# A change to a kernel

A Trainium2 kernel in Tile for eight cores. Each change is traced through the code before it is run; then its result is given, and at the end why.

## The inputs

From the reference program:

~~~python
D_MODEL = 1024
BATCH = 1
SEQ = 2048
DEPTH = 1
GRID_W = 64
CTX_LEN = 256
N_FOURIER_GROUPS = 4
FOURIER_GROUP_DIM = 128
FOURIER_WIDTH = N_FOURIER_GROUPS * FOURIER_GROUP_DIM
NA_HEADS = 8
HEAD_DIM = 64
NA_WIDTH = NA_HEADS * HEAD_DIM
IN_WIDTH = FOURIER_WIDTH + 3 * NA_WIDTH
WIN_ROWS = 8
WIN_COLS = 16
N_BRANCHES = 2
D_FF = 4 * D_MODEL
ROPE_THETA = 10000.0
NORM_EPS = 1e-6
N_MOD = 6
kernel_name = "hybrid_fourier_natten_dit_block"
_drawn_inputs = setup_float32
def setup_float32(seed: int = 0) -> dict:
    key = jax.random.key(0)
    ks = jax.random.split(key, 20)
    nrm = lambda k, shape, s: jax.random.normal(k, shape, jnp.float32) * s
    return {
        "x": nrm(ks[0], (BATCH, SEQ, D_MODEL), 1.0),
        "c": nrm(ks[1], (BATCH, D_MODEL), 1.0),
        "ctx": nrm(ks[2], (BATCH, CTX_LEN, D_MODEL), 1.0),
        "c_ctx": nrm(ks[3], (D_MODEL,), 1.0),
        "w_ada": nrm(ks[4], (DEPTH, D_MODEL, N_MOD * D_MODEL), D_MODEL ** -0.5),
        "b_ada": nrm(ks[5], (DEPTH, N_MOD * D_MODEL), 0.02),
        "norm1_g": 1.0 + nrm(ks[6], (DEPTH, D_MODEL), 0.02),
        "norm2_g": 1.0 + nrm(ks[7], (DEPTH, D_MODEL), 0.02),
        "w_in": nrm(ks[8], (DEPTH, D_MODEL, IN_WIDTH), D_MODEL ** -0.5),
        "q_norm_g": 1.0 + nrm(ks[9], (DEPTH, HEAD_DIM), 0.02),
        "k_norm_g": 1.0 + nrm(ks[10], (DEPTH, HEAD_DIM), 0.02),
        "rpb": nrm(ks[11], (DEPTH, NA_HEADS, 2 * WIN_ROWS - 1, 2 * WIN_COLS - 1), 0.1),
        "w_branch_gate": nrm(ks[12], (DEPTH, D_MODEL, N_BRANCHES * D_MODEL), D_MODEL ** -0.5),
        "w_fourier_out": nrm(ks[13], (DEPTH, FOURIER_WIDTH, D_MODEL), FOURIER_WIDTH ** -0.5),
        "w_attn_out": nrm(ks[14], (DEPTH, NA_WIDTH, D_MODEL), NA_WIDTH ** -0.5),
        "w_out": nrm(ks[15], (DEPTH, D_MODEL, D_MODEL), D_MODEL ** -0.5),
        "w_mlp1": nrm(ks[16], (DEPTH, D_MODEL, D_FF), D_MODEL ** -0.5),
        "w_mlp2": nrm(ks[17], (DEPTH, D_FF, D_MODEL), D_FF ** -0.5),
    }
def setup_float32(seed=0):
    import zlib
    import numpy as np
    out = dict(_drawn_inputs(seed))
    spreads = {}
    factors = {'norm1_g': 8.0, 'norm2_g': 3.38, 'q_norm_g': 8.0, 'k_norm_g': 8.0, 'rpb': 8.0}
    for name, (base, spread) in spreads.items():
        noise = np.random.default_rng([zlib.crc32(name.encode()), seed]).standard_normal(out[name].shape)
        drawn = base * np.exp(spread * noise) if base else spread * noise
        out[name] = __import__('jax').numpy.asarray(drawn.astype(out[name].dtype))
    for name, factor in factors.items():
        out[name] = (out[name] * factor).astype(out[name].dtype)
    return out
def setup_inputs():
    return {k: jnp.asarray(v).astype(jnp.bfloat16) for k, v in setup_float32(0).items()}
~~~

## The kernel

This version passes the check below. Parts that the changes do not touch are left out, as marked.

~~~python
import numpy as np
import concourse.bass as bass
from concourse import mybir
BF = mybir.dt.bfloat16
F16 = mybir.dt.float16
F32 = mybir.dt.float32
ALU = mybir.AluOpType
AF = mybir.ActivationFunctionType
KB = 1024
GROUPS = [list(range(8))]
ENGINES = {getattr(mybir.EngineType, e) for e in ("PE", "SP", "Pool", "DVE", "Activation")}
def input_shard_spec():
    eight = ("core_a", "core_b", "hbm")
    return {
        "ctx": (None, eight, None),
        "rpb": (None, eight, None, None),
        "w_ada": (None, eight, None),
        "c": (None, eight),
        "c_ctx": (eight,),
    }
def _tables():
    p = np.arange(128)
    ident = np.eye(128, dtype=np.float16)
    block = (p[:, None] // 16 == p[None, :] // 16).astype(np.float16)
    d = np.arange(128)[:, None]
    rt = np.concatenate(
        [np.cos(2 * np.pi * d * np.arange(65)[None] / 128), np.sin(2 * np.pi * d * np.arange(1, 64)[None] / 128)], 1
    ) / 16.0
    ones = np.ones((128, 128), np.float16)
    q, key = p, np.arange(64)
    c = q % 64
    a = q // 64
    cs = np.clip(c - 8, 0, 48)
    col_ok = (key[None] >= cs[:, None]) & (key[None] < cs[:, None] + 16)
    colmask = np.where(col_ok, 0.0, -30000.0)
    rho = np.arange(9)
    row_ok = (rho[None] >= a[:, None]) & (rho[None] < a[:, None] + 8)
    inner = np.where(row_ok[:, :, None] & col_ok[:, None, :], 0.0, -30000.0).reshape(128, 576)
    consts = np.concatenate([ident, block, rt, ones], 1).astype(np.float16)
    masks = np.concatenate([colmask, inner], 1).astype(np.float16)
    loc = 2 * p[:, None] + np.arange(2)[None]
    n = (loc // 128 * 1024 + loc % 128)[:, None, :] + 128 * np.arange(8)[None, :, None]
    k = 128 * np.arange(8)[:, None] + np.arange(128)[None]
    ang = 2 * np.pi * ((n[None, :, :, :, None] * k[:, None, None, None, :]) % 2048) / 2048
    cs_t = (np.stack([np.cos(ang), np.sin(ang)], 4) / 32.0).reshape(8, 128, 4096).astype(np.float16)
    i = p % 16
    freq = 10000.0 ** (-(2.0 * i) / 32.0)
    rope = np.zeros((8, 128, 2, 68), np.float16)
    for r in range(8):
        ang = freq[:, None] * np.concatenate([2 * r + np.array([0, 1, 16, 17]), np.arange(64)])[None]
        rope[r, :, 0], rope[r, :, 1] = np.cos(ang), np.sin(ang)
    flip = np.zeros((128, 128), np.float16)
    flip[p, a * 64 + 63 - c] = 1.0
    return consts, masks, cs_t, rope, flip
def kernel(tc, ins, outs):
    nc = tc.nc
    consts_np, masks_np, cs_np, rope_np, flip_np = _tables()
    t_consts = nc.inline_tensor(consts_np, name="t_consts")
    t_masks = nc.inline_tensor(masks_np, name="t_masks")
    t_cs = nc.inline_tensor(cs_np, name="t_cs")
    t_rope = nc.inline_tensor(rope_np, name="t_rope")
    t_flip = nc.inline_tensor(flip_np, name="t_flip")
    w_in = ins["w_in"][0].rearrange("(k p) n -> p k n", p=128)
    w_gate = ins["w_branch_gate"][0].rearrange("(k p) n -> p k n", p=128)
    w_fo = ins["w_fourier_out"][0].rearrange("(k p) n -> p k n", p=128)
    w_ao = ins["w_attn_out"][0].rearrange("(k p) n -> p k n", p=128)
    w_out = ins["w_out"][0].rearrange("(k p) n -> p k n", p=128)
    w_1 = ins["w_mlp1"][0].rearrange("(k p) n -> p k n", p=128)
    w_2 = ins["w_mlp2"][0].rearrange("(k p) n -> p k n", p=128)
    w_ada = ins["w_ada"][0]
    b_ada = ins["b_ada"]
    out = outs[0][0].rearrange("(t r p) n -> p r t n", r=8, t=2)
    with (
        tc.sbuf_pool(name="sb", bufs=1) as pool,
        tc.psum_pool(name="ps", bufs=1) as pp,
        tc.tile_pool(name="dr", bufs=1, space=bass.MemoryType.DRAM) as dpool,
        tc.manual_schedule(engines=ENGINES),
    ):
        cnt = [0]
        def S(name, shape, dt, off):
            cnt[0] += 1
            return pool.tile(shape, dt, name=f"{name}_{cnt[0]}", offset=int(off * KB))
        def mm(shape, dt=F32):
            return pp.tile(shape, dt, name="mm", tag="mm", bufs=3)
        def big(shape, dt=F32):
            return pp.tile(shape, dt, name="big", tag="big", bufs=2)
        def aux(shape, dt=F32):
            return pp.tile(shape, dt, name="aux", tag="aux", bufs=1)
        def after(inst, other, why):
            tc.add_manual_dep(
                inst.ins, other.ins.name,
                mybir.DependencyInfo(mybir.DependencyClass.Sync, mybir.DependencyReason.DATA), reason=why,
            )
        chain = []
        def load(dst, src, behind=None):
            d = nc.sync.dma_start(out=dst, in_=src)
            if behind is not None:
                after(d, behind, "the exchange goes first")
            elif len(chain) >= 2:
                after(d, chain[-2], "short DMA queue")
            chain.append(d)
            return d
        xt = S("xt", [128, 2, 1024], BF, 160)
        hxT = S("hxT", [128, 8, 288], F16, 164)
        qT = S("qT", [128, 8, 256], F16, 168.5)
        kT = S("kT", [128, 8, 288], F16, 172.5)
        vtok = S("vtok", [128, 18, 64], F16, 177)
        vT = S("vT", [64, 8, 32], F16, 179.5)
        th = S("th", [128, 16, 256], F16, 181.5)
        cst = S("cst", [128, 512], F16, 189.5)
        ident, block, rtab, ones = (cst[:, 128 * i : 128 * i + 128] for i in range(4))
        msk = S("msk", [128, 640], F16, 190.5)
        colmask, inner = msk[:, 0:64], msk[:, 64:640]
        yrecv = S("yrecv", [128, 2, 8, 64], F16, 59)
        pall = S("pall", [128, 8, 2, 512], F16, 112)
        sm = 62.0
        ad1 = S("ad1", [128, 32], F32, sm)
        ad1all = S("ad1all", [128, 16, 2], F32, sm + 0.125)
        ad2 = S("ad2", [128, 32], F32, sm + 0.25)
        ad2all = S("ad2all", [128, 4, 8], F32, sm + 0.375)
        ad1in = S("ad1in", [128, 9, 32], F32, 76)
        ad2in = S("ad2in", [128, 9, 32], F32, 57)
        sT = S("sT", [128, 2], F16, sm + 0.5)
        gn = S("gn", [128, 64], F32, sm + 0.8125)
        gqk = S("gqk", [128, 16], F32, sm + 0.625)
        modA = S("modA", [128, 16], F32, sm + 0.6875)
        st = S("st", [128, 16], F32, sm + 0.75)
        cT = S("cT", [128, 2], BF, sm + 1.125)
        cE = S("cE", [128, 2], F32, sm + 1.1875)
        epsb = S("epsb", [128, 2], F32, sm + 1.25)
        nmx = S("nmx", [128, 16], F32, sm + 1.3125)
        rsum = S("rsum", [128, 32], F32, sm + 1.375)
        gn_r = S("gn_r", [64, 128], BF, sm + 1.5)
        gq_r = S("gq_r", [8, 16], BF, sm + 1.75)
        wad1 = S("wad1", [128, 2048], BF, 64)
        nc.sync.dma_start(out=wad1[:], in_=w_ada[:, 0:2048])
        nc.scalar.dma_start(out=cT[:, 0:1], in_=ins["c"][0].rearrange("(p k) -> p k", k=1))
        nc.scalar.dma_start(out=cT[:, 1:2], in_=ins["c_ctx"].rearrange("(p k) -> p k", k=1))
        nc.scalar.preload_act_table_set("natural_log_exp_and_others")
        pid = nc.sync.partition_id()
        nc.sync.dma_start(out=xt[:, 0], in_=ins["x"][0][bass.ds(pid * 128, 128)])
        nc.sync.dma_start(out=xt[:, 1], in_=ins["x"][0][bass.ds(pid * 128 + 1024, 128)])
        ct = S("ct", [32, 1024], BF, 128)
        rp = S("rp", [15, 128], BF, 56)
        rps = S("rps", [15, 31], BF, 56.25)
        nc.scalar.dma_start(out=ct[:], in_=ins["ctx"][0])
        nc.gpsimd.dma_start(out=gq_r[0:4], in_=ins["q_norm_g"][0].rearrange("(j i) -> j i", j=4))
        nc.gpsimd.dma_start(out=gq_r[4:8], in_=ins["k_norm_g"][0].rearrange("(j i) -> j i", j=4))
        nc.gpsimd.dma_start(out=gn_r[0:8], in_=ins["norm1_g"][0].rearrange("(r c) -> r c", r=8))
        nc.gpsimd.dma_start(out=gn_r[8:16], in_=ins["norm2_g"][0].rearrange("(r c) -> r c", r=8))
        nc.gpsimd.dma_start(out=gn_r[16:64], in_=b_ada[0].rearrange("(r c) -> r c", r=48))
        win = {}
        for idx, g in enumerate((2, 1, 3, 0)):
            win[g] = S("win", [128, 8, 512], BF, 8 * idx)
        nc.sync.dma_start(out=cst[:], in_=t_consts[:, :])
        chain.append(nc.sync.dma_start(out=win[2][:, 4:6], in_=w_in[:, 4:6, 1024:1536]))
        zero = S("zero", [128, 512], F16, 150)
        nc.vector.memset(zero[:], 0.0)
        pk = [big([128, 2, 512]) for _ in range(2)]
        warmed = [0]
        def warm(n):
            for _ in range(n):
                j = warmed[0] % 4
                nc.tensor.matmul(
                    pk[j // 2][:, j % 2], lhsT=zero[:, 0:128], rhs=zero[:], start=warmed[0] < 4, stop=False
                )
                warmed[0] += 1
        warm(9)
        nc.vector.memset(epsb[:, 0:1], 1e-6)
        nc.vector.memset(epsb[:, 1:2], 64e-6)
        with tc.collective(
            replica_groups=GROUPS,
            shared_outs=[ad1in[:, 0:8], ad2in[:, 0:8], kT[0:64], vtok[:, 0:16], vT[:], qT[0:64], pall[:], yrecv[:]],
            sems=8,
        ) as cc:
            s_ad1, s_ad2, s_k, s_q, s_v, s_c, s_p, s_y = cc.sems
            nc.scalar.activation(out=cE[:], in_=cT[:], func=AF.Exp, scale=-1.0)
            nc.vector.tensor_scalar(out=cE[:], in0=cE[:], scalar1=1.0, scalar2=None, op0=ALU.add)
            nc.vector.reciprocal(out=cE[:], in_=cE[:])
            nc.vector.tensor_tensor(out=sT[:], in0=cE[:], in1=cT[:], op=ALU.mult)
            sq = S("sq", [128, 1024], F16, 130)
            sqx = S("sqx", [128, 1024], F16, 136)
            xh = S("xh", [128, 2, 1024], F16, 132)
            ch = S("ch", [32, 1024], F16, 138)
            def mean(c, src, out_):
                nc.vector.tensor_tensor_reduce(
                    out=out_, in0=src, in1=src, scale=1.0 / 1024, scalar=1e-6, op0=ALU.mult, op1=ALU.add, accum_out=c
                )
            def half(c, src, pn):
                nc.scalar.activation(
                    out=sq[0:pn, 0:512], in_=src[:, 512:1024], func=AF.Square, scale=1.0 / 32,
                    accum_out=st[0:pn, 3 + c : 4 + c],
                )
                mean(st[0:pn, c : c + 1], src[:, 0:512], sqx[0:pn, 0:512])
            def log(c, pn, more):
                nc.scalar.activation(out=st[0:pn, c : c + 1], in_=st[0:pn, c : c + 1], func=AF.Ln, bias=more)
            def root(c, pn):
                nc.scalar.activation(out=st[0:pn, c : c + 1], in_=st[0:pn, c : c + 1], func=AF.Exp, scale=-0.5)
            half(2, ct, 32)
            grep = S("grep", [8, 8, 16], BF, 61)
            nc.vector.tensor_copy(grep[:], gq_r[:].unsqueeze(1).to_broadcast([8, 8, 16]))
            pa = aux([128, 32])
# ... lines 203 to 206 left out
            ad1_ready = nc.vector.tensor_copy(ad1[:], pa[:])
            n = cc.remote_dma_broadcast_einops(ad1in[:, 0:8], ad1[:], remote_sem=s_ad1, repeat="R p f -> S p R f")
            cc.wait_inc(s_ad1, n, acquire=[ad1in[:, 0:8]])
            half(0, xt[:, 0], 128)
            log(2, 32, st[0:32, 5:6])
# ... lines 212 to 218 left out
            for t in range(2):
                w = 512 if t else 1024
                nc.vector.tensor_scalar(
                    out=xh[:, t, 0:w], in0=xt[:, t, 0:w], scalar1=st[:, t : t + 1], scalar2=None, op0=ALU.mult
                )
            load(win[2][:, 6:8], w_in[:, 6:8, 1024:1536], behind=ad1_ready)
            chain.append(nc.sync.dma_start(out=win[2][:, 0:4], in_=w_in[:, 0:4, 1024:1536]))
            rope = S("rope", [128, 2, 68], F16, 157)
            nc.sync.dma_start(out=rope[:], in_=t_rope[bass.ds(pid, 1)][0])
            nc.gpsimd.dma_start(out=rps[:], in_=ins["rpb"][0, 0])
            load(win[1][:], w_in[:, :, 512:1024])
            load(win[3][:], w_in[:, :, 1536:2048])
            rpd = dpool.tile([15, 128], BF, name="rpd")
            nc.gpsimd.memset(rp[:], 0.0)
            nc.gpsimd.tensor_copy(rp[:, 48:79], rps[:])
            nc.gpsimd.memset(kT[64:128], 0.0)
            nc.gpsimd.memset(qT[64:128], 0.0)
            nc.sync.dma_start(out=rpd[:], in_=rp[:])
            load(win[0][:], w_in[:, :, 0:512])
            flip = S("flip", [128, 128], F16, 56.5)
            nc.sync.dma_start(out=flip[:], in_=t_flip[:, :])
            nc.sync.dma_start(out=msk[:], in_=t_masks[:, :])
            tbf = S("tbf", [128, 14, 64], BF, 158)
            for a in range(2):
                src = bass.AP(rpd[:].tensor, rpd[:].offset + (1 - a) * 128, [[1, 64], [128, 14], [1, 64]])
                nc.sync.dma_start(out=tbf[64 * a : 64 * a + 64], in_=src)
            wg = [S("wg", [128, 8, 512], BF, off) for off in (64, 72, 80, 88)]
            load(wg[0][:], w_gate[:, :, 0:512])
            pg = aux([128, 72])
            warm(4)
            nc.tensor.matmul(pg[:, 0:64], lhsT=gn_r[:], rhs=ident[0:64, 0:64], start=True, stop=True)
            nc.tensor.matmul(
                pg[:, 64:72], lhsT=grep[:].rearrange("p a b -> p (a b)"), rhs=ident[0:8, 0:8], start=True, stop=True
            )
            warm(2)
            wperm, tabs = {}, {}
            for g, off in ((2, 32), (1, 40)):
                wperm[g] = S("wperm", [128, 8, 4, 8, 16], BF, off)
            def permute(g, ks, copy=nc.vector.tensor_copy):
                for k in ks:
                    copy(
                        wperm[g][:, k].rearrange("p j h i -> p h j i"),
                        win[g][:, k].rearrange("p (h j i) -> p h j i", h=8, j=4),
                    )
            nc.scalar.copy(
                ad1in[:, 8].rearrange("p (m c) -> p m c", c=2), pg[:, 16:32].unsqueeze(2).to_broadcast([128, 16, 2])
            )
            nc.scalar.copy(gn[:], pg[:, 0:64])
# ... lines 267 to 289 left out
            def context(k0, k1):
                nc.vector.tensor_tensor(
                    out=hc[:, k0:k1], in0=pc[:, k0:k1],
                    in1=modA[:, 8 + k0 : 8 + k1].unsqueeze(2).to_broadcast([128, k1 - k0, 32]), op=ALU.mult
                )
                nc.vector.tensor_tensor(
                    out=hxT[:, k0:k1, 256:288], in0=hc[:, k0:k1],
                    in1=shf[:, k0:k1, 1:2].to_broadcast([128, k1 - k0, 32]), op=ALU.add
                )
            def token(k):
                out_ = hxT[:, k, 0:256]
                if k < 4:
                    nc.vector.tensor_scalar(
                        out=out_, in0=px[0][:, k], scalar1=modA[:, k : k + 1], scalar2=shf[:, k, 0:1],
                        op0=ALU.mult, op1=ALU.add,
                    )
                else:
                    nc.scalar.activation(
                        out=out_, in_=px[1][:, k - 4], func=AF.Identity, scale=modA[:, k : k + 1],
                        bias=shf[:, k, 0:1],
                    )
# ... lines 311 to 323 left out
            def tables(w, a):
                if a == 0:
                    tabs[w] = S("T0", [128, 4, 256], F16, 48 + 4 * w), S("T1", [128, 4, 256], F16, 50 + 4 * w)
                T0, T1 = tabs[w]
                for T, jj, src, neg in ((T0, 0, 0, 0), (T0, 1, 1, 1), (T1, 0, 1, 0), (T1, 1, 0, 0)):
                    j = 2 * a + jj
                    if a:
                        angle = rope[:, src, 4:68].unsqueeze(1).to_broadcast([128, 4, 64])
                    else:
                        angle = rope[:, src, 0:4].unsqueeze(2).to_broadcast([128, 4, 64])
                    o = T[:, j].rearrange("p (r c) -> p r c", r=4)
                    gain = gqk[:, 8 * neg + 4 * w + j : 8 * neg + 4 * w + j + 1]
                    if w:
                        nc.scalar.activation(out=o, in_=angle, func=AF.Copy, scale=gain)
                    else:
                        nc.gpsimd.tensor_scalar(out=o, in0=angle, scalar1=gain, scalar2=None, op0=ALU.mult)
            tables(1, 0)
            tables(0, 0)
            tables(0, 1)
            wad2 = S("wad2", [128, 4096], BF, 104)
            csb = S("csb", [128, 8, 2, 2, 128], F16, 96)
            vr = S("vr", [128, 2, 512], F16, 150)
            vrc = S("vrc", [128, 4, 32], F16, 152)
            def project_v(t):
                ps = mm([128, 512])
                for k in range(8):
                    nc.tensor.matmul(
                        ps[:], lhsT=hxT[:, k, 128 * t : 128 * t + 128], rhs=win[3][:, k], start=k == 0, stop=k == 7
                    )
                nc.scalar.copy(vr[:, t], ps[:])
                if t:
                    n = cc.remote_dma_broadcast_einops(
                        vtok[:, 0:16].rearrange("p (t r) d -> p t r d", t=2), vr[:], remote_sem=s_v,
                        rearrange="R p t (S d) -> S p t R d",
                    )
                    cc.wait_inc(s_v, n, acquire=[vtok[:, 0:16]])
            def project_vc():
                ps = mm([128, 4, 32])
                for j in range(4):
                    for k in range(8):
# ... lines 364 to 366 left out
                        )
                nc.scalar.copy(vrc[:], ps[:])
                n = cc.remote_dma_broadcast_einops(vT[:], vrc[:], remote_sem=s_c, rearrange=pat)
                cc.wait_inc(s_c, n, acquire=[vT[:]])
                load(wg[1][:], w_gate[:, :, 512:1024], behind=cc.last_trigger)
                load(csb[:].rearrange("p a b c d -> p (a b c d)"), t_cs[bass.ds(pid, 1)][0])
            def project(w, g):
                nt = 288 if w else 256
                raw = S("raw", [128, 4, nt], F16, 128 if w else 130.5)
                sqk = S("sqk", [128, 4, nt], BF, 133 if w else 135.5)
# ... lines 377 to 401 left out
            def rotate(w, raw, sqk, nt):
# ... lines 403 to 426 left out
                if w:
                    n = cc.remote_dma_broadcast_einops(kT[0:64], rv, remote_sem=s_k, rearrange=pat)
                    cc.wait_inc(s_k, n, acquire=[kT[0:64]])
                else:
                    n = cc.remote_dma_broadcast_einops(qT[0:64], rv, remote_sem=s_q, rearrange=pat)
                    cc.wait_inc(s_q, n, acquire=[qT[0:64]])
            fT = S("fT", [128, 4, 256], F16, 152.5)
            def four(g):
                ps = mm([128, 256])
                for k in range(8):
                    nc.tensor.matmul(
                        ps[:], lhsT=win[0][:, k, 128 * g : 128 * g + 128], rhs=hxT[:, k, 0:256],
                        start=k == 0, stop=k == 7,
                    )
                nc.scalar.copy(fT[:, g], ps[:])
            def gate(m):
                ps = mm([128, 256])
                for k in range(8):
                    nc.tensor.matmul(
                        ps[:], lhsT=wg[m // 4][:, k, 128 * (m % 4) : 128 * (m % 4) + 128], rhs=hxT[:, k, 0:256],
                        start=k == 0, stop=k == 7,
                    )
                nc.scalar.activation(out=th[:, m], in_=ps[:], func=AF.Tanh, scale=0.5)
# ... lines 450 to 489 left out
            def geom(t):
                edge = t in bE
                return edge, 768 if edge else 832, min(max(t - 2, 0), 12)
            def score(t):
# ... lines 494 to 504 left out
                if not edge:
# ... lines 506 to 508 left out
                    )
                nc.tensor.matmul(ps[:, 512:768], lhsT=qs, rhs=kT[:, :, 256:288], start=True, stop=True)
                sc = S("sc", [128, 832], F32, 8 + 3.5 * (t % 2))
                nc.vector.tensor_tensor_reduce(
                    out=sc[:, 0:nk], in0=ps[:, 0:nk], in1=bias[:, 0:nk], scale=-1.0, scalar=3.0e38, op0=ALU.add,
                    op1=ALU.min, accum_out=nmx[:, t : t + 1],
                )
                live[t] = sc
            def weigh(t):
                edge, nk, b0 = geom(t)
                sc = live[t]
                pr = prs[t % 2]
                nc.scalar.activation(
                    out=pr[:, 0:nk], in_=sc[:, 0:nk], func=AF.Exp, scale=-1.0, bias=nmx[:, t : t + 1],
                    accum_out=rsum[:, t : t + 1],
                )
                live[t] = pr
# ... lines 526 to 528 left out
            score(1)
            pq = S("pq", [128, 2, 512], F16, 155)
            for t in range(2):
                ps = mm([128, 4, 128])
                for g in range(4):
                    nc.tensor.matmul(
                        ps[:, g], lhsT=fT[:, g].rearrange("p (m e) -> p e m", e=2)[:, t], rhs=rtab,
                        start=True, stop=True,
                    )
                copy = nc.vector.tensor_copy if t else nc.scalar.copy
                copy(pq[:, t, 0:260].rearrange("p (g l) -> p g l", g=4), ps[:, :, 0:65])
                copy(pq[:, t, 260:512].rearrange("p (g l) -> p g l", g=4), ps[:, :, 65:128])
            n = cc.remote_dma_broadcast_einops(pall[:], pq[:], remote_sem=s_p, repeat="R p a f -> S p R a f")
            cc.wait_inc(s_p, n, acquire=[pall[:]])
            p_sent = cc.last_trigger
            weigh(0)
            weigh(1)
            pv = aux([128, 2, 64], F16)
            for u in range(2):
                nc.tensor.transpose(
                    pv[:, u], vT[:, 4 * u : 4 * u + 4].rearrange("d r t -> d (r t)"), ident[0:64, 0:64]
                )
            nc.vector.tensor_copy(vtok[:, 16:18], pv[:])
            load(wg[2][:], w_gate[:, :, 1024:1536], behind=p_sent)
            load(wad2[:], w_ada[:, 2048:6144])
            load(wg[3][:], w_gate[:, :, 1536:2048])
            fo = S("fo", [128, 4, 1024], BF, 128)
            load(fo[:], w_fo)
            ao = S("ao", [128, 4, 1024], BF, 136)
            load(ao[:], w_ao)
            wo = S("wo", [128, 8, 1024], BF, 144)
            for h in range(2):
                load(wo[:, :, 512 * h : 512 * h + 512], w_out[:, :, 512 * h : 512 * h + 512])
            def flip_p(t):
                edge, nk, b0 = geom(t)
                pr = live[t]
                pt = mm([128, 7, 128], F16)
                nu = 6 if edge else 7
                for u in range(nu):
                    nc.tensor.transpose(pt[:, u], pr[:, 128 * u : 128 * u + 128], ident)
                pT = S("pT", [128, 7, 128], F16, 19.5 + 1.75 * (t % 2))
                nc.vector.tensor_copy(pT[:, 0:nu], pt[:, 0:nu])
                nc.vector.reciprocal(out=rsum[:, 16 + t : 17 + t], in_=rsum[:, t : t + 1])
                live[t] = pT
            def values(t):
                edge, nk, b0 = geom(t)
                pT = live.pop(t)
                units = [b0, b0 + 1, b0 + 2, b0 + 3, 16, 17] + ([] if edge else [b0 + 4])
                if t % 8 == 0:
                    live["y"] = aux([128, 8, 64])
                pys = live["y"]
                for u, vi in enumerate(units):
                    nc.tensor.matmul(
                        pys[:, t % 8], lhsT=pT[:, u], rhs=vtok[:, vi], start=u == 0, stop=u == len(units) - 1
                    )
                nc.vector.tensor_scalar(
                    out=yout[:, t], in0=pys[:, t % 8], scalar1=rsum[:, 16 + t : 17 + t], scalar2=None, op0=ALU.mult
                )
            gate(0)
            gate(1)
            eo = [S("eo", [128, 512], F16, 29 + e) for e in range(2)]
            yfT = S("yfT", [128, 4, 256], F16, 32)
            def seq(e):
                ps = mm([128, 512])
                for h, (c0, c1) in enumerate(((0, 260), (260, 512))):
                    for r in range(8):
                        nc.tensor.matmul(
                            ps[:, c0:c1], lhsT=csb[:, r, e, h], rhs=pall[:, r, e, c0:c1], start=r == 0, stop=r == 7
                        )
                nc.scalar.copy(eo[e][:], ps[:])
            def spread(t):
                ab = S("ab", [128, 512], F16, 34 + t)
                nc.gpsimd.tensor_tensor(
                    out=ab[:], in0=eo[0][:], in1=eo[1][:], op=ALU.subtract if t else ALU.add
                )
                A = ab[:, 0:260].rearrange("p (g l) -> p g l", g=4)
                B = ab[:, 260:512].rearrange("p (g l) -> p g l", g=4)
                yf = S("yf", [128, 4, 128], F16, 36 + t)
                nc.gpsimd.tensor_copy(yf[:, :, 0:65:64], A[:, :, 0:65:64])
                nc.gpsimd.tensor_tensor(out=yf[:, :, 1:64], in0=A[:, :, 1:64], in1=B, op=ALU.subtract)
                full = yf[:]
                rev = bass.AP(full.tensor, full.offset + 127, [full.ap[0], [128, 4], [-1, 63]])
                nc.gpsimd.tensor_tensor(out=rev, in0=A[:, :, 1:64], in1=B, op=ALU.add)
                return yf
            def flip_y(t, yf):
                pt = mm([128, 4, 128], F16)
                for g in range(4):
                    nc.tensor.transpose(pt[:, g], yf[:, g], ident)
                nc.scalar.copy(yfT[:, :, 128 * t : 128 * t + 128], pt[:])
            uf = S("uf", [128, 8, 256], F16, 40)
            def merge_f(m):
                ps = mm([128, 256])
                for k in range(4):
                    nc.tensor.matmul(
                        ps[:], lhsT=fo[:, k, 128 * m : 128 * m + 128], rhs=yfT[:, k], start=k == 0, stop=k == 3
                    )
                nc.vector.scalar_tensor_tensor(
                    out=uf[:, m], in0=th[:, m], scalar=1.0, in1=ps[:], op0=ALU.add, op1=ALU.mult
                )
            gb = S("gb", [128, 2, 1024], F16, 48)
            gd = dpool.tile([16, 128], F16, name="gd")
            gcol = S("gcol", [128, 16], F16, 44)
            grow = S("grow", [16, 128], F16, 44.25)
            def gains():
                ps = mm([128, 128])
                nc.tensor.matmul(ps[0:16], lhsT=gcol[:], rhs=ident, start=True, stop=True)
                nc.scalar.copy(grow[:], ps[0:16])
                nc.gpsimd.dma_start(out=gd[:], in_=grow[:])
                nc.gpsimd.dma_start(
                    out=gb[:].rearrange("p w f -> p (w f)"), in_=bass.AP(gd[:].tensor, gd[:].offset, [[0, 128], [1, 2048]])
                )
            mod2 = S("mod2", [128, 8], F32, 61.5)
            def finish_ada():
                nc.vector.tensor_reduce(
                    out=ad2all[:].rearrange("p m k -> p (m k)"), in_=ad2in[:].rearrange("p r f -> p f r"),
                    axis=mybir.AxisListType.X, op=ALU.add,
                )
                nc.vector.scalar_tensor_tensor(
                    out=mod2[:], in0=ad2all[:, 2], scalar=1.0, in1=gn[:, 8:16], op0=ALU.add, op1=ALU.mult
                )
                for w, (col, f) in enumerate(((0, 0.5), (3, 1.0))):
                    nc.gpsimd.tensor_scalar(
                        out=gcol[:, 8 * w : 8 * w + 8], in0=ad2all[:, col], scalar1=f, scalar2=None, op0=ALU.mult
                    )
            def ada2():
                pa = mm([128, 32])
                for m in range(32):
                    nc.tensor.matmul(
                        pa[:, m : m + 1], lhsT=wad2[:, 128 * m : 128 * m + 128], rhs=sT[:, 0:1], start=True, stop=True
                    )
                nc.vector.tensor_copy(ad2[:], pa[:])
                nc.vector.tensor_copy(ad2in[:, 8], gn[:, 32:64])
                n = cc.remote_dma_broadcast_einops(ad2in[:, 0:8], ad2[:], remote_sem=s_ad2, repeat="R p f -> S p R f")
                cc.wait_inc(s_ad2, n, acquire=[ad2in[:, 0:8]])
            fill = {t: [] for t in range(16)}
            for m, t in enumerate((0, 1, 2, 3, 4, 7, 8, 9, 10, 11, 12, 13, 14)):
                fill[t].append(lambda m=m: gate(m + 2))
            yfs = {}
            fill[5].append(lambda: seq(0))
            fill[6].append(lambda: seq(1))
            fill[7].append(ada2)
            fill[8].append(lambda: yfs.update({0: spread(0), 1: spread(1)}))
            fill[10].append(finish_ada)
            fill[11].append(lambda: flip_y(0, yfs[0]))
            fill[12] += [lambda: flip_y(1, yfs[1]), gains]
            fill[14] += [lambda: merge_f(0), lambda: flip_p(15)]
            fill[15] += [lambda: merge_f(1), lambda: merge_f(2)]
            for t in range(16):
                if t < 15:
                    flip_p(t)
                for f in fill[t]:
                    f()
                if t < 14:
                    score(t + 2)
                    weigh(t + 2)
                values(t)
            n = cc.remote_dma_broadcast_einops(
                yrecv[:], yout[:], remote_sem=s_y, rearrange="R p (a S) f -> S p a R f"
            )
            cc.wait_inc(s_y, n, acquire=[yrecv[:]])
            y_sent = cc.last_trigger
            w1, w2 = [], {}
            for g in range(8):
                w1.append(S("w1", [128, 8, 512], BF, (64, 72, 96, 112, 120, 80, 104, 88)[g]))
                load(w1[g][:], w_1[:, :, 512 * g : 512 * g + 512], behind=y_sent if g == 2 else None)
            gate(15)
            nc.scalar.preload_act_table_set("natural_log_exp_and_others")
# ... lines 696 to 698 left out
            for t in range(2):
                pt = mm([128, 4, 128], F16)
                for g in range(4):
                    nc.tensor.transpose(
# ... lines 703 to 726 left out
        def hidden(m, t0, t1):
            nt = t1 - t0
            ps = mm([128, nt])
            for k in range(8):
                nc.tensor.matmul(
                    ps[:], lhsT=w1[m // 4][:, k, 128 * (m % 4) : 128 * (m % 4) + 128], rhs=h2T[:, k, t0:t1],
                    start=k == 0, stop=k == 7,
                )
            rl = S("rl", [128, 256], BF, 186.5 + 0.5 * (m % 2))
            nc.scalar.activation(out=rl[:, 0:nt], in_=ps[:], func=AF.Relu)
            nc.vector.tensor_tensor(out=aT[m // 8][:, m % 8, t0:t1], in0=rl[:, 0:nt], in1=rl[:, 0:nt], op=ALU.mult)
        def wout(t, c0, c1, slot, first=None, square=True):
            ps = big([128, c1 - c0])
            for k in range(8):
# ... lines 741 to 748 left out
            if square:
                squares(t, c0, c1, slot)
        def squares(t, c0, c1, slot):
            nc.scalar.activation(
                out=S("sq2", [128, c1 - c0], F16, 176.5 + 2 * t + c0 / 512)[:], in_=x2[:, t, c0:c1], func=AF.Square,
                scale=1.0 / 32, accum_out=st[:, 3 + slot : 4 + slot],
            )
        def partial(t):
            c = 3 + 3 * t
            nc.vector.scalar_tensor_tensor(
                out=st[:, c : c + 1], in0=st[:, c : c + 1], scalar=1e-6, in1=st[:, c + 1 : c + 2], op0=ALU.add,
                op1=ALU.add,
            )
        def norm(t):
            c = 3 + 3 * t
            r_ = st[:, 10 + t : 11 + t]
            nc.scalar.activation(out=r_, in_=st[:, c + 2 : c + 3], func=AF.Ln, bias=st[:, c : c + 1])
            nc.scalar.activation(out=r_, in_=r_, func=AF.Exp, scale=-0.5)
        xh2 = [S("xh2", [128, 1024], F16, 182.5 + 2 * t) for t in range(2)]
        def scaled(t):
            nc.vector.tensor_scalar(
                out=xh2[t][:], in0=x2[:, t], scalar1=st[:, 10 + t : 11 + t], scalar2=None, op0=ALU.mult
            )
        def flip_x(t):
            pt = [mm([128, 4, 128], F16) for _ in range(2)]
            for k in range(8):
                nc.tensor.transpose(pt[k // 4][:, k % 4], xh2[t][:, 128 * k : 128 * k + 128], ident)
            return pt
        def shift(t, pt, ks):
            for k in ks:
                out_ = h2T[:, k, 128 * t : 128 * t + 128]
# ... lines 780 to 802 left out
        def flip_a(t):
            for g in range(2):
                pt = mm([128, 4, 128], BF)
                for u in range(4):
                    nc.tensor.transpose(pt[:, u], toks[t, g][:, 128 * u : 128 * u + 128], identb)
                nc.vector.tensor_copy(aT[0][:, 4 * g : 4 * g + 4, 128 * t : 128 * t + 128], pt[:])
# ... lines 809 to 828 left out
        def second():
            pb = flip_x(1)
            shift(1, pb, (4, 0, 5, 1, 6, 2, 7, 3))
# ... lines 832 to 842 left out
        with tc.collective(replica_groups=GROUPS, shared_outs=[o[:] for o in orecv], sems=9) as cc:
            stores = {}
            order = {0: (), 1: (0,), 2: (1,), 3: (2,), 4: (3,), 5: (4, 5), 6: (), 7: (), 8: (6, 8)}
            for q, (h, c0, c1, t) in enumerate(pieces):
# ... lines 847 to 858 left out
                n = cc.remote_dma_broadcast_einops(got, ob[:], remote_sem=cc.sems[q], repeat="R p f -> S p R f")
                cc.wait_inc(cc.sems[q], n, acquire=[got])
                stores[q] = (t, slice(512 * h + c0 // 256 * 256, 512 * h + c0 // 256 * 256 + 256))
                for u in order[q]:
# ... lines 863 to 865 left out
~~~

## The check

Each version is built for the chip and then run in the instruction-level simulator with its race detector on. The run must end, and the outputs must be finite and agree with the reference within bounds. A version can fail by a data race, a semaphore race, a deadlock, NaN or inf, wrong values, a read of memory that it has not written, or a refusal by the build. The simulator fills memory that was never written with NaN and refuses most reads of bytes that still belong to an earlier tile. Tile gives a tile its slot at its first write; tiles of one tag take their slots in the order in which the code first writes them, while other ready work may be reordered; a deadlock over slots is found when the kernel is built.

## Change 1, to the kernel above

~~~diff
--- before.py
+++ after.py
@@ -23,9 +23,8 @@
     ident = np.eye(128, dtype=np.float16)
     block = (p[:, None] // 16 == p[None, :] // 16).astype(np.float16)
     d = np.arange(128)[:, None]
-    rt = np.concatenate(
-        [np.cos(2 * np.pi * d * np.arange(65)[None] / 128), np.sin(2 * np.pi * d * np.arange(1, 64)[None] / 128)], 1
-    ) / 16.0
+    seg = [np.cos(2 * np.pi * d * np.arange(65)[None] / 128), np.sin(2 * np.pi * d * np.arange(1, 64)[None] / 128)]
+    rt = np.concatenate(seg, 1) / 16.0
     ones = np.ones((128, 128), np.float16)
     q, key = p, np.arange(64)
     c = q % 64
@@ -40,9 +39,12 @@
     masks = np.concatenate([colmask, inner], 1).astype(np.float16)
     loc = 2 * p[:, None] + np.arange(2)[None]
     n = (loc // 128 * 1024 + loc % 128)[:, None, :] + 128 * np.arange(8)[None, :, None]
-    k = 128 * np.arange(8)[:, None] + np.arange(128)[None]
+    span = np.stack([8 * np.arange(8), 120 - 8 * np.arange(8)], 1)
+    k = 128 * np.arange(4)[None, :, None, None] + span[:, None, :, None] + np.arange(9)[None, None, None]
+    k = k.reshape(8, 72)
     ang = 2 * np.pi * ((n[None, :, :, :, None] * k[:, None, None, None, :]) % 2048) / 2048
-    cs_t = (np.stack([np.cos(ang), np.sin(ang)], 4) / 32.0).reshape(8, 128, 4096).astype(np.float16)
+    cs_t = np.stack([np.cos(ang), np.sin(ang)], 4) / 32.0
+    cs_t = cs_t.transpose(0, 1, 3, 2, 4, 5).reshape(8, 128, 2304).astype(np.float16)
     i = p % 16
     freq = 10000.0 ** (-(2.0 * i) / 32.0)
     rope = np.zeros((8, 128, 2, 68), np.float16)
@@ -62,7 +64,7 @@
     t_flip = nc.inline_tensor(flip_np, name="t_flip")
     w_in = ins["w_in"][0].rearrange("(k p) n -> p k n", p=128)
     w_gate = ins["w_branch_gate"][0].rearrange("(k p) n -> p k n", p=128)
-    w_fo = ins["w_fourier_out"][0].rearrange("(k p) n -> p k n", p=128)
+    w_fo = ins["w_fourier_out"][0]
     w_ao = ins["w_attn_out"][0].rearrange("(k p) n -> p k n", p=128)
     w_out = ins["w_out"][0].rearrange("(k p) n -> p k n", p=128)
     w_1 = ins["w_mlp1"][0].rearrange("(k p) n -> p k n", p=128)
@@ -105,12 +107,13 @@
         qT = S("qT", [128, 8, 256], F16, 168.5)
         kT = S("kT", [128, 8, 288], F16, 172.5)
         vtok = S("vtok", [128, 18, 64], F16, 177)
-        vT = S("vT", [64, 8, 32], F16, 179.5)
+        vT = S("vT", [64, 8, 32], F16, 58.25)
         th = S("th", [128, 16, 256], F16, 181.5)
         cst = S("cst", [128, 512], F16, 189.5)
         ident, block, rtab, ones = (cst[:, 128 * i : 128 * i + 128] for i in range(4))
         msk = S("msk", [128, 640], F16, 190.5)
         colmask, inner = msk[:, 0:64], msk[:, 64:640]
+        yfr = S("yfr", [128, 8, 2, 4, 2, 8], F16, 179.5)
         yrecv = S("yrecv", [128, 2, 8, 64], F16, 59)
         pall = S("pall", [128, 8, 2, 512], F16, 112)
         sm = 62.0
@@ -126,6 +129,7 @@
         modA = S("modA", [128, 16], F32, sm + 0.6875)
         st = S("st", [128, 16], F32, sm + 0.75)
         cT = S("cT", [128, 2], BF, sm + 1.125)
+        keep = S("keep", [128, 2], F32, sm + 1.28125)
         cE = S("cE", [128, 2], F32, sm + 1.1875)
         epsb = S("epsb", [128, 2], F32, sm + 1.25)
         nmx = S("nmx", [128, 16], F32, sm + 1.3125)
@@ -170,10 +174,12 @@
         nc.vector.memset(epsb[:, 1:2], 64e-6)
         with tc.collective(
             replica_groups=GROUPS,
-            shared_outs=[ad1in[:, 0:8], ad2in[:, 0:8], kT[0:64], vtok[:, 0:16], vT[:], qT[0:64], pall[:], yrecv[:]],
-            sems=8,
+            shared_outs=[
+                ad1in[:, 0:8], ad2in[:, 0:8], kT[0:64], vtok[:, 0:16], vT[:], qT[0:64], pall[:], yfr[:], yrecv[:]
+            ],
+            sems=9,
         ) as cc:
-            s_ad1, s_ad2, s_k, s_q, s_v, s_c, s_p, s_y = cc.sems
+            s_ad1, s_ad2, s_k, s_q, s_v, s_c, s_p, s_f, s_y = cc.sems
             nc.scalar.activation(out=cE[:], in_=cT[:], func=AF.Exp, scale=-1.0)
             nc.vector.tensor_scalar(out=cE[:], in0=cE[:], scalar1=1.0, scalar2=None, op0=ALU.add)
             nc.vector.reciprocal(out=cE[:], in_=cE[:])
@@ -231,6 +237,9 @@
             rpd = dpool.tile([15, 128], BF, name="rpd")
             nc.gpsimd.memset(rp[:], 0.0)
             nc.gpsimd.tensor_copy(rp[:, 48:79], rps[:])
+            nc.gpsimd.memset(keep[:], 1.0)
+            nc.gpsimd.memset(keep[0:1], 0.0)
+            nc.gpsimd.memset(keep[64:65], 0.0)
             nc.gpsimd.memset(kT[64:128], 0.0)
             nc.gpsimd.memset(qT[64:128], 0.0)
             nc.sync.dma_start(out=rpd[:], in_=rp[:])
@@ -341,7 +350,7 @@
             tables(0, 0)
             tables(0, 1)
             wad2 = S("wad2", [128, 4096], BF, 104)
-            csb = S("csb", [128, 8, 2, 2, 128], F16, 96)
+            csb = S("csb", [128, 8, 2, 2, 72], F16, 96)
             vr = S("vr", [128, 2, 512], F16, 150)
             vrc = S("vrc", [128, 4, 32], F16, 152)
             def project_v(t):
@@ -536,8 +545,9 @@
                         start=True, stop=True,
                     )
                 copy = nc.vector.tensor_copy if t else nc.scalar.copy
-                copy(pq[:, t, 0:260].rearrange("p (g l) -> p g l", g=4), ps[:, :, 0:65])
-                copy(pq[:, t, 260:512].rearrange("p (g l) -> p g l", g=4), ps[:, :, 65:128])
+                copy(
+                    pq[:, t].rearrange("p (c g l) -> p g c l", c=2, g=4), ps[:].rearrange("p g (c l) -> p g c l", c=2)
+                )
             n = cc.remote_dma_broadcast_einops(pall[:], pq[:], remote_sem=s_p, repeat="R p a f -> S p R a f")
             cc.wait_inc(s_p, n, acquire=[pall[:]])
             p_sent = cc.last_trigger
@@ -553,7 +563,12 @@
             load(wad2[:], w_ada[:, 2048:6144])
             load(wg[3][:], w_gate[:, :, 1536:2048])
             fo = S("fo", [128, 4, 1024], BF, 128)
-            load(fo[:], w_fo)
+            lo = w_fo.rearrange("(q g d) n -> d g q n", q=2, g=2)
+            for g in range(2):
+                load(fo[64 * g : 64 * g + 64, 0:2], lo[0:64, g])
+                src = bass.AP(w_fo.tensor, w_fo.offset + (128 * g + 127) * 1024, [[256 * 1024, 2], [-1024, 63], [1, 1024]])
+                load(fo[64 * g + 1 : 64 * g + 64, 2:4].rearrange("p q n -> q p n"), src)
+                load(fo[64 * g : 64 * g + 1, 2:4], lo[64:65, g])
             ao = S("ao", [128, 4, 1024], BF, 136)
             load(ao[:], w_ao)
             wo = S("wo", [128, 8, 1024], BF, 144)
@@ -586,35 +601,67 @@
                 )
             gate(0)
             gate(1)
-            eo = [S("eo", [128, 512], F16, 29 + e) for e in range(2)]
+            eo = [S("eo", [128, 4, 72], F16, 29 + 0.75 * e) for e in range(2)]
+            nq = S("nq", [4, 2, 72], F16, 30.5)
+            ny = S("ny", [4, 16, 2, 8], F16, 31)
+            yfx = S("yfx", [128, 16, 4, 2, 8], F16, 34)
             yfT = S("yfT", [128, 4, 256], F16, 32)
             def seq(e):
-                ps = mm([128, 512])
-                for h, (c0, c1) in enumerate(((0, 260), (260, 512))):
+                ps = mm([128, 5, 72])
+                for c in range(4):
                     for r in range(8):
                         nc.tensor.matmul(
-                            ps[:, c0:c1], lhsT=csb[:, r, e, h], rhs=pall[:, r, e, c0:c1], start=r == 0, stop=r == 7
+                            ps[:, c], lhsT=pall[:, r, e, 128 * c : 128 * c + 128], rhs=csb[:, r, e, c // 2],
+                            start=r == 0, stop=r == 7,
                         )
-                nc.scalar.copy(eo[e][:], ps[:])
-            def spread(t):
-                ab = S("ab", [128, 512], F16, 34 + t)
-                nc.gpsimd.tensor_tensor(
-                    out=ab[:], in0=eo[0][:], in1=eo[1][:], op=ALU.subtract if t else ALU.add
-                )
-                A = ab[:, 0:260].rearrange("p (g l) -> p g l", g=4)
-                B = ab[:, 260:512].rearrange("p (g l) -> p g l", g=4)
-                yf = S("yf", [128, 4, 128], F16, 36 + t)
-                nc.gpsimd.tensor_copy(yf[:, :, 0:65:64], A[:, :, 0:65:64])
-                nc.gpsimd.tensor_tensor(out=yf[:, :, 1:64], in0=A[:, :, 1:64], in1=B, op=ALU.subtract)
-                full = yf[:]
-                rev = bass.AP(full.tensor, full.offset + 127, [full.ap[0], [128, 4], [-1, 63]])
-                nc.gpsimd.tensor_tensor(out=rev, in0=A[:, :, 1:64], in1=B, op=ALU.add)
-                return yf
-            def flip_y(t, yf):
-                pt = mm([128, 4, 128], F16)
+                for r in range(8):
+                    nc.tensor.matmul(
+                        ps[0:4, 4], lhsT=pall[:, r, e, 256:512].rearrange("p (g l) -> p g l", g=4)[:, :, 0],
+                        rhs=csb[:, r, e, 0], start=r == 0, stop=r == 7,
+                    )
+                nc.scalar.copy(eo[e][:, 0:2], ps[:, 0:2])
+                nc.scalar.activation(out=eo[e][:, 2:4], in_=ps[:, 2:4], func=AF.Copy, scale=keep[:, 0:1])
+                nc.scalar.copy(nq[:, e], ps[0:4, 4])
+            def back(ap, dims):
+                last = ap.offset + sum(-s * (n - 1) for s, n in dims if s < 0)
+                return bass.AP(ap.tensor, last, [ap.ap[0], *[list(d) for d in dims]])
+            def spread():
+                tot = [S("tot", [128, 4, 72], F16, 36 + 0.75 * t) for t in range(2)]
+                for t, op in enumerate((ALU.add, ALU.subtract)):
+                    nc.gpsimd.tensor_tensor(out=tot[t][:], in0=eo[0][:], in1=eo[1][:], op=op)
+                    n0, n1 = (nq[:, e].rearrange("p (b j) -> p b j", j=9) for e in range(2))
+                    nc.gpsimd.tensor_tensor(out=ny[:, :, t][:, 0:8], in0=n0[:, :, 0:8], in1=n1[:, :, 0:8], op=op)
+                    mir = back(ny[:, 8:16, 1 - t], [[-16, 8], [-1, 8]])
+                    nc.gpsimd.tensor_tensor(out=mir, in0=n0[:, :, 1:9], in1=n1[:, :, 1:9], op=op)
+                for t in range(2):
+                    u, v = (tot[t][:, 2 * c : 2 * c + 2].rearrange("p q (b j) -> p q b j", j=9) for c in range(2))
+                    for sign, op, inv in ((0, ALU.subtract, ALU.add), (1, ALU.add, ALU.subtract)):
+                        cs_ = slice(2 * sign, 2 * sign + 2)
+                        nc.gpsimd.tensor_tensor(
+                            out=yfx[:, 0:8, cs_, t].rearrange("p b q i -> p q b i"), in0=u[:, :, :, 0:8],
+                            in1=v[:, :, :, 0:8], op=op,
+                        )
+                        mir = back(yfx[:, 8:16, cs_, 1 - t], [[16, 2], [-64, 8], [-1, 8]])
+                        nc.gpsimd.tensor_tensor(out=mir, in0=u[:, :, :, 1:9], in1=v[:, :, :, 1:9], op=inv)
                 for g in range(4):
-                    nc.tensor.transpose(pt[:, g], yf[:, g], ident)
-                nc.scalar.copy(yfT[:, :, 128 * t : 128 * t + 128], pt[:])
+                    nc.gpsimd.dma_start(
+                        out=yfx[64 * (g % 2) : 64 * (g % 2) + 1, :, 2 + g // 2], in_=ny[g : g + 1]
+                    )
+                n = cc.remote_dma_broadcast_einops(
+                    yfr[:].rearrange("p r a c t i -> p r (a c t i)"),
+                    yfx[:].rearrange("p (s a) c t i -> p s (a c t i)", a=2), remote_sem=s_f,
+                    rearrange="R p S f -> S p R f",
+                )
+                cc.wait_inc(s_f, n, acquire=[yfr[:]])
+            def gather():
+                full = yfr[:]
+                for a in range(2):
+                    src = bass.AP(
+                        full.tensor, full.offset + (64 + 7 * 128 if a else 0),
+                        [full.ap[0], [8, 8], [-128 if a else 128, 8], [1, 8]],
+                    )
+                    out_ = yfT[:].rearrange("p c (t l) -> p (c t) l", t=2)[:, :, 64 * a : 64 * a + 64]
+                    nc.gpsimd.tensor_copy(out_.rearrange("p f (r i) -> p f r i", i=8), src)
             uf = S("uf", [128, 8, 256], F16, 40)
             def merge_f(m):
                 ps = mm([128, 256])
@@ -663,14 +710,13 @@
             fill = {t: [] for t in range(16)}
             for m, t in enumerate((0, 1, 2, 3, 4, 7, 8, 9, 10, 11, 12, 13, 14)):
                 fill[t].append(lambda m=m: gate(m + 2))
-            yfs = {}
             fill[5].append(lambda: seq(0))
             fill[6].append(lambda: seq(1))
             fill[7].append(ada2)
-            fill[8].append(lambda: yfs.update({0: spread(0), 1: spread(1)}))
+            fill[8].append(spread)
             fill[10].append(finish_ada)
-            fill[11].append(lambda: flip_y(0, yfs[0]))
-            fill[12] += [lambda: flip_y(1, yfs[1]), gains]
+            fill[11].append(gather)
+            fill[12].append(gains)
             fill[14] += [lambda: merge_f(0), lambda: flip_p(15)]
             fill[15] += [lambda: merge_f(1), lambda: merge_f(2)]
             for t in range(16):
~~~

### Trace

1. The diff, hunk by hunk.
- `rt` is split into `seg` and a concatenate, with the same arguments.
- `k` becomes 72 frequencies per core; `cs_t` gains a transpose and 2304 columns.
- `w_fo` becomes a raw [512, 1024] AP.
- `vT` moves to 58.25; `yfr` is new at 179.5; `keep` is new at sm+1.28125; semaphore `s_f` is new.
- `csb` becomes [128, 8, 2, 2, 72] at 96.
- The `pq` copy gets a (c g l) order.
- `fo` is loaded by six DMAs.
- `eo`, `nq`, `ny`, `yfx` and `tot` take 29 to 37.3. `seq` swaps its operands, `spread` sends, and `gather` replaces `flip_y`.
- The `fill` entries 8, 11 and 12 change.

2. `rt`: the same two arrays on axis 1, divided by 16. No change.

3. Table shapes. `span` is (8, 2), and `k` broadcasts to (8, 4, 2, 9), reshaped to (8, 72). `n` is `(loc // 128 * 1024 + loc % 128)[:, None, :]` plus `128 * np.arange(8)[None, :, None]`, so (128, 8, 2): partition, source core r, parity e. `ang` is (8, 128, 8, 2, 72), and the stack on axis 4 gives (core, p, r, e, h, 72). Then `cs_t.transpose(0, 1, 3, 2, 4, 5)` swaps axes 2 and 3, leaving (core, p, e, r, h, 72) in 2·8·2·72 = 2304 columns.
Which order does the reader use? `csb` is declared `[128, 8, 2, 2, 72]`, is filled flat by `csb[:].rearrange("p a b c d -> p (a b c d)")`, and is read as `csb[:, r, e, c // 2]`. That reads flat pair 2r+e, while the table puts (r, e) at pair 8e+r.
Trips: r=0, e=0 reads pair 0, correct. r=0, e=1 reads pair 1, which holds r=1, e=0. r=3, e=1 reads pair 7, which holds r=7, e=0. r=4, e=0 reads pair 8, which holds r=0, e=1. r=7, e=1 reads pair 15, correct. Only two of the sixteen pairs match.

4. Does another hunk reorder the other operand to match? `pall[:, r, e, ...]` comes from `repeat="R p a f -> S p R a f"`, so it is r then a. Here a is the token parity t, from `"p (m e) -> p e m"` indexed by `t`. `pall` is [128, 8, 2, 512], so r=3, e=1 really holds tokens of core 3, odd parity. The product pairs core 3's data with the angles of core 7's even tokens. The matmul is legal and finite, but the DFT sum is wrong. This is a certain value fault on every schedule; the remaining places decide whether something fails earlier.

5. `seq` PSUM. `mm([128, 5, 72])` is 1440 bytes, under one 2 KiB bank. Five accumulation groups share it, each run to `stop` before the next starts. As the Trainium skill's PSUM page states, the starting matmul clears bits and not data, so finished columns stay. `ps[0:4, 4]` is written on four partitions, and only `ps[0:4, 4]` is read. No unwritten read. The stationary slice `[:, :, 0]` is 4 columns at step 64, and `rhs` has 72 columns.

6. `pq`. For c=1, l=0 the copied column is 64, the cosine at 64; l=1..63 are the sines. 2·4·64 = 512 columns, all written. The Nyquist rows sit at partitions 0 and 64 of chunks 2 and 3. `keep` is 1.0 with zeros there, written whole by gpsimd before those two rows, and the activation with `scale=keep[:, 0:1]` removes them. `keep` is 8 bytes at 1.28125, clear of `epsb` (8 bytes at 1.25) and `nmx` at 1.3125.

7. Space. `vT` is 512 bytes, 58.25 to 58.75; `ad2in` is 1152 bytes from 57, ending at 58.125; `yrecv` starts at 59. `yfr` is 2048 bytes, 179.5 to 181.5, where `th` begins. `eo` ends at 30.31, `nq` runs from 30.5 to 30.78, `ny` 31 to 31.5, `yfT` 32 to 34, `yfx` 34 to 36, and `tot` ends at 37.31. `csb` is 4608 bytes, ending at 100.5 below `wad2` at 104. Whether an unprinted tile sits at 31 or at 180 cannot be seen from the printed lines.

8. `spread` indices. `back(ny[:, 8:16, 1 - t], [[-16, 8], [-1, 8]])` adds 112+7, so it starts at block 15, element 7, and descends to block 8, element 0; in bounds. For `yfx` the steps are 16 for the chunk, -64 for the block and -1, adding 448+7, and the tile's rows are 64 elements per block; in bounds. Together the t=0 and t=1 trips write blocks 0..7 and 8..15 for both t and all four chunks, so `yfx` is complete. The four `nc.gpsimd.dma_start` calls overwrite rows 0 and 64 of chunks 2 and 3; Tile sees both tiles and makes the semaphores.

9. Are the destinations right? Core r's span is 8r and 120-8r within each 128. Block b=2i+a goes to core S=i. The mirror of block 2i, 1024-128i-8r-j, lies in block 15-2i at local offset 120-8r. `gather` reads a=1 from `64 + 7 * 128` with step -128, so local position 64+8r' comes from r=7-r', which is 120-8r. Consistent. The gather's source elements are all named in `shared_outs` as `yfr[:]` and acquired by the wait on `s_f`.

10. `fo`. With l=1, `(128 * g + 127) * 1024` gives row 128g+127, stepping down to 128g+65 at l=63; l=0 takes `lo[64:65, g]`. All 128 partitions and four chunks are written.
The middle load has the destination `.rearrange("p q n -> q p n")`: partitions are the second dimension of an SBUF access pattern. The Trainium skill's DMA page warns that such a pattern builds but mis-addresses on the chip, with only a plain transposed form refused. If the simulator follows the flat meaning, the shapes (2, 63, 1024) agree and the data is right; if not, values are wrong or a later `merge_f` reads unwritten bytes. A build refusal is also possible here. This stays a secondary risk.

11. Semaphores. Nine sems are unpacked into nine names, and `s_f` has one send and one wait. The last fill 11 precedes `merge_f` at fill 14, and `yfT` is written whole by the two gather copies: 8 (c t) pairs by 64 columns, a=0 and a=1. Removing `flip_y` only takes two users off tag `mm`, so no slot cycle arises.

12. Weighing. The reorder in step 3 is certain: fourteen of sixteen angle blocks are wrong, so `eo`, `yfT` and every `uf` are finite but wrong, and the Fourier branch feeds the output on all cores. The order of dimensions in the `fo` destination is the other exposure, with refusal likely the only way it would come first. The forecast is finite outputs that disagree with the reference.

Verdict before the run: it gives wrong values (chance of passing: 3 in 100).

### Result

The version was refused by the build.

~~~text
ValueError: I-639: neuron-cc cannot compile the DMA traced at kernel.py:116. Its destination access pattern on fo_91_637 is [[1024, 2], [4096, 63], [1, 1024]] ([step, count] in elements, after Bass reshaped it to match the other side), starting at element 6144. Dim 0 has a step of 1024, but dim 0 on SB visits partitions, which are 4096 elements apart in this tensor. To stay inside one partition, make that partition dim 0 with a count of 1 and put the steps in later dims, for example tile[p : p + 1, :].rearrange("o (a b) -> o a b", b=...). To visit several partitions, step a multiple of 4096 elements, or issue one DMA for each step of dim 0.
~~~

## Trying a fix

Step 10 found it: line 116's destination on `fo` puts the two chunks (step 1024) ahead of the 63 partitions (step 4096). A repair must put the partitions first on both sides. Step 3's reversed (r, e) order, hidden by the refusal, is mended in the table too.

~~~diff
--- before.py
+++ after.py
@@ -45,5 +45,5 @@
     ang = 2 * np.pi * ((n[None, :, :, :, None] * k[:, None, None, None, :]) % 2048) / 2048
     cs_t = np.stack([np.cos(ang), np.sin(ang)], 4) / 32.0
-    cs_t = cs_t.transpose(0, 1, 3, 2, 4, 5).reshape(8, 128, 2304).astype(np.float16)
+    cs_t = cs_t.reshape(8, 128, 2304).astype(np.float16)
     i = p % 16
     freq = 10000.0 ** (-(2.0 * i) / 32.0)
@@ -567,6 +567,6 @@
             for g in range(2):
                 load(fo[64 * g : 64 * g + 64, 0:2], lo[0:64, g])
-                src = bass.AP(w_fo.tensor, w_fo.offset + (128 * g + 127) * 1024, [[256 * 1024, 2], [-1024, 63], [1, 1024]])
-                load(fo[64 * g + 1 : 64 * g + 64, 2:4].rearrange("p q n -> q p n"), src)
+                src = bass.AP(w_fo.tensor, w_fo.offset + (128 * g + 127) * 1024, [[-1024, 63], [256 * 1024, 2], [1, 1024]])
+                load(fo[64 * g + 1 : 64 * g + 64, 2:4], src)
                 load(fo[64 * g : 64 * g + 1, 2:4], lo[64:65, g])
             ao = S("ao", [128, 4, 1024], BF, 136)
~~~

Both sides of the load become 63 by 2 by 1024, with partitions in dim 0 and the same row for every element. The table then matches `csb[:, r, e, c // 2]` in 2304 unchanged columns. No tile or DMA is added. What remains is an unprinted tile near 31, or ordering of the small `keep` memsets and the added exchange. The mirror and gather indices check out by hand, so a pass is likelier than not. Chance of passing: 80 in 100.

The patched version was refused by the build.

~~~text
ValueError: I-639: neuron-cc cannot compile the DMA traced at kernel.py:98. Its source access pattern on w_fourier_out is [[-1024, 63], [262144, 2], [1, 1024]] ([step, count] in elements, after Bass reshaped it to match the other side), starting at element 130048. Dim 0 has a step of -1024, and only a later dim may step backwards through DRAM. Issue one DMA for each step of dim 0, or copy in forward order and reorder afterwards (a matmul with a flipped identity reverses the partitions of finite values).
~~~

### A second try, on top of the first

The first fault is gone: the destination on `fo` now passes. The patch fell short on the source. Moving the partitions first put the step of -1024 with count 63 into dim 0 on `w_fourier_out`, starting at 130048, which is 127 * 1024, so g is 0. The message lets only a later dim step backwards through DRAM, while the partitions on SBUF must be dim 0, so no single load from DRAM to SBUF can reverse these rows. A repair can reverse them where partitions play no part. A scratch DRAM tile does this: one copy with dim 0 over the four 128-row blocks (step 131072) and the backward step in dim 1, then forward loads. One DMA per row would also do, but takes 126 of them.

~~~diff
--- before.py
+++ after.py
@@ -565,8 +565,11 @@
             fo = S("fo", [128, 4, 1024], BF, 128)
             lo = w_fo.rearrange("(q g d) n -> d g q n", q=2, g=2)
+            fod = dpool.tile([252, 1024], BF, name="fod")
+            src = bass.AP(w_fo.tensor, w_fo.offset + 127 * 1024, [[128 * 1024, 4], [-1024, 63], [1, 1024]])
+            load(fod[:].rearrange("(b l) n -> b l n", b=4), src)
+            hi = fod[:].rearrange("(q g l) n -> l g q n", q=2, g=2)
             for g in range(2):
                 load(fo[64 * g : 64 * g + 64, 0:2], lo[0:64, g])
-                src = bass.AP(w_fo.tensor, w_fo.offset + (128 * g + 127) * 1024, [[-1024, 63], [256 * 1024, 2], [1, 1024]])
-                load(fo[64 * g + 1 : 64 * g + 64, 2:4], src)
+                load(fo[64 * g + 1 : 64 * g + 64, 2:4], hi[:, g])
                 load(fo[64 * g : 64 * g + 1, 2:4], lo[64:65, g])
             ao = S("ao", [128, 4, 1024], BF, 136)
~~~

The copy's dim 0 steps forward and both loads after it are forward with partitions first. Block 2q+g, row l-1 holds weight row 128(2q+g)+128-l, as the mirrored features need. Tile orders the loads behind the copy through `fod`. The new risks are the extra DRAM tile and a refusal of the DRAM-to-DRAM pattern; the unprinted tiles and the new exchange also remain untested, since both refusals came before any run. Chance of passing: 75 in 100.

The patched version passed the check.

The run confirms that the copy through `fod` and the reordered table build and give outputs within bounds; the patched version was not run on a chip. It cures all the faults, and the added order is what `fod` needs and the queue order that `load` gives each transfer. It gives up the direct load of the mirrored rows. "no single load from DRAM to SBUF can reverse these rows" goes too far: the message bars a backward dim 0 on the DRAM side, and no descending destination was tried. The table hunk was never run alone.

## Why change 1 failed

Two rules meet at this load. On the SBUF side dim 0 visits partitions, as the first message states and the Trainium skill's DMA page says in its rules for kernel authors. On the DRAM side the second message allows a backward step in a later dim only. The change's load met the second rule by breaking the first, and putting the partitions first turned that round.

The kernel before the change was safe on both counts: `load(fo[:], w_fo)` read forward with the partitions leading. The reversal was done on chip, by the descending `rev` output in `spread`. The patched version reverses the rows between two DRAM tensors, where no dim is a partition, and then loads them forward. That removes the cause, not merely the complaint.

A table filled flat must also be laid out in the order of its reader's indices. Before the change the stack order was already that of `csb`.

On a chip. The build refuses this version, so no program exists and nothing reaches a chip.

The trace in hindsight. Step 10 reached the deciding line and cited the page's warning, but left it as "a secondary risk" with "A build refusal is also possible here". It did not check whether the pattern counts as a "plain transposed form". Writing the steps out would have shown a bare swap of the partition dim with a free dim.

Step 12 then ranked a run-time value fault above it, while saying refusal was "the only way it would come first". A build refusal precedes any value.

The first try mended the destination without testing the source that it reordered, whose backward step had moved to dim 0.

Step 3's value fault is supported by the code: pairs 2r+e and 8e+r agree only at (0, 0) and (7, 1). The patched version drops the transpose and passes. The failing version never ran, so no run shows its wrong values.

To carry over. When a change rearranges a DMA, write out the [step, count] list of both sides and check that dim 0 steps whole partition rows in SBUF and does not step backwards in DRAM; where either fails, weigh a build refusal ahead of any value fault found elsewhere.
